# A change to a kernel

A Trainium2 kernel in Tile for eight cores. Each change is traced through the code before it is run; then its result is given, and at the end why.

## The inputs

From the reference program:

~~~python
D_MODEL = 1024
BATCH = 1
SEQ = 256
DEPTH = 1
MEM_LEN = 256
MEM_HEADS = 4
MEM_HEAD_DIM = D_MODEL // MEM_HEADS
A_HEADS = 8
A_HEAD_DIM = 64
A_WIDTH = A_HEADS * A_HEAD_DIM
MOBA_BLOCK = 256
MOBA_TOPK = 3
B_HEADS = 4
B_QK_DIM = 64
B_V_DIM = 2 * B_QK_DIM
B_QK_WIDTH = B_HEADS * 2 * B_QK_DIM
B_WIDTH = B_HEADS * B_V_DIM
MIX_WIDTH = A_WIDTH + B_WIDTH
IN_WIDTH = 3 * A_WIDTH + 2 * B_QK_WIDTH + B_WIDTH
IN_SPLITS = [A_WIDTH, 2 * A_WIDTH, 3 * A_WIDTH, 3 * A_WIDTH + B_QK_WIDTH, 3 * A_WIDTH + 2 * B_QK_WIDTH]
N_ATT_HEADS = A_HEADS + B_HEADS
REL_BUCKETS = 32
REL_MAX_DIST = 128
D_FF = -(-8 * D_MODEL // (3 * 256)) * 256
Q_BLOCK = 128
EPS = 1e-6
NEG_INF = -1e30
kernel_name = "hybrid_moba_diffattn_parallel_heads"
_drawn_inputs = setup_float32
def setup_float32(seed: int = 0) -> dict:
    key = jax.random.key(0)
    ks = jax.random.split(key, 24)
    f32 = jnp.float32
    def w(k, shape, fan_in):
        return jax.random.normal(k, shape, f32) * (fan_in ** -0.5)
    def gain(k, shape):
        return 1.0 + 0.02 * jax.random.normal(k, shape, f32)
    return {
        "x": jax.random.normal(ks[0], (BATCH, SEQ, D_MODEL), f32),
        "mem": jax.random.normal(ks[1], (BATCH, MEM_LEN, D_MODEL), f32),
        "mix_norm_g": gain(ks[2], (DEPTH, D_MODEL)),
        "w_in": w(ks[3], (DEPTH, D_MODEL, IN_WIDTH), D_MODEL),
        "moba_out_g": gain(ks[4], (DEPTH, A_WIDTH)),
        "diff_lambda": 0.1 * jax.random.normal(ks[5], (DEPTH, 4, B_QK_DIM), f32),
        "diff_subln_g": gain(ks[6], (DEPTH, B_V_DIM)),
        "w_out": w(ks[7], (DEPTH, MIX_WIDTH, D_MODEL), MIX_WIDTH),
        "rel_bias_table": 0.5 * jax.random.normal(ks[8], (REL_BUCKETS, N_ATT_HEADS), f32),
        "cross_norm_g": gain(ks[9], (DEPTH, D_MODEL)),
        "mem_norm_g": gain(ks[10], (DEPTH, D_MODEL)),
        "w_cq": w(ks[11], (DEPTH, D_MODEL, MEM_HEADS * MEM_HEAD_DIM), D_MODEL),
        "w_ck": w(ks[12], (DEPTH, D_MODEL, MEM_HEADS * MEM_HEAD_DIM), D_MODEL),
        "w_cv": w(ks[13], (DEPTH, D_MODEL, MEM_HEADS * MEM_HEAD_DIM), D_MODEL),
        "w_co": w(ks[14], (DEPTH, MEM_HEADS * MEM_HEAD_DIM, D_MODEL), MEM_HEADS * MEM_HEAD_DIM),
        "ffn_norm_g": gain(ks[15], (DEPTH, D_MODEL)),
        "w_gate": w(ks[16], (DEPTH, D_MODEL, D_FF), D_MODEL),
        "w_up": w(ks[17], (DEPTH, D_MODEL, D_FF), D_MODEL),
        "w_down": w(ks[18], (DEPTH, D_FF, D_MODEL), D_FF),
        "final_norm_g": gain(ks[19], (D_MODEL,)),
    }
def setup_float32(seed=0):
    import zlib
    import numpy as np
    out = dict(_drawn_inputs(seed))
    spreads = {}
    factors = {'moba_out_g': 5.146,
     'diff_subln_g': 5.799,
     'cross_norm_g': 8.0,
     'mem_norm_g': 8.0,
     'ffn_norm_g': 4.955,
     'final_norm_g': 2.853}
    for name, (base, spread) in spreads.items():
        noise = np.random.default_rng([zlib.crc32(name.encode()), seed]).standard_normal(out[name].shape)
        drawn = base * np.exp(spread * noise) if base else spread * noise
        out[name] = __import__('jax').numpy.asarray(drawn.astype(out[name].dtype))
    for name, factor in factors.items():
        out[name] = (out[name] * factor).astype(out[name].dtype)
    return out
def setup_inputs():
    return {k: jnp.asarray(v).astype(jnp.bfloat16) for k, v in setup_float32(0).items()}
~~~

## The kernel

This version passes the check below.

~~~python
import math
import ml_dtypes
import numpy as np
import concourse.bass as bass
from concourse import mybir
BF = mybir.dt.bfloat16
HF = mybir.dt.float16
F32 = mybir.dt.float32
Alu = mybir.AluOpType
Act = mybir.ActivationFunctionType
AX = mybir.AxisListType
ENG = mybir.EngineType
GROUPS = [list(range(8))]
ALL = ("core_a", "core_b", "hbm")
EPS = 1e-6
NEG = -1e30
LAMBDA_INIT = 0.8 - 0.6 * math.exp(0.0)
BUCKET_STARTS = list(range(17)) + [19, 21, 24, 27, 31, 35, 40, 46, 52, 59, 67, 77, 87, 99, 113]
FF = [(0, 128), (128, 128), (256, 96)]
def input_shard_spec():
    return {
        "w_in": (None, None, "hbm"),
        "moba_out_g": (None, ("core_a", "core_b")),
        "w_out": (None, None, ALL),
        "w_cq": (None, None, ("core_a", "core_b")),
        "w_ck": (None, None, ("core_a", "core_b")),
        "w_cv": (None, None, ("core_a", "core_b")),
        "w_co": (None, None, ALL),
        "cross_norm_g": (None, ALL),
        "ffn_norm_g": (None, ALL),
        "w_gate": (None, None, ALL),
        "w_up": (None, None, ALL),
        "w_down": (None, ALL, None),
    }
def _bucket_onehot():
    oh = np.zeros((33, 512), np.float32)
    for j in range(512):
        d = 255 - j
        if d < 0:
            oh[32, j] = 1.0
        else:
            oh[max(b for b, s in enumerate(BUCKET_STARTS) if d >= s), j] = 1.0
    return oh.astype(ml_dtypes.bfloat16)
def _identities():
    eye = np.eye(128, dtype=np.float32)
    return np.concatenate([eye, eye[::-1]], axis=1).astype(ml_dtypes.bfloat16)
def _row_group_ones():
    key = np.arange(128) // 4
    return (key[:, None] == key[None, :]).astype(np.float32)
def kernel(tc, ins, outs):
    nc = tc.nc
    c_ident = nc.inline_tensor(_identities(), name="c_ident")
    c_onehot = nc.inline_tensor(_bucket_onehot(), name="c_onehot")
    c_rows = nc.inline_tensor(_row_group_ones(), name="c_rows")
    w_in = ins["w_in"][0].rearrange("(k p) n -> p k n", p=128)
    def kpn(name):
        return ins[name][0].rearrange("(k p) n -> p k n", p=128)
    with (
        tc.sbuf_pool(name="sb", bufs=1) as sb,
        tc.psum_pool(name="ps", bufs=1) as ps,
    ):
        def tl(shape, dt, name):
            return sb.tile(shape, dt, name=name)
        def psf(name):
            return ps.tile([128, 512], F32, name=name, tag="mm", bufs=5)
        def psb(name, dt=HF):
            return ps.tile([128, 1024], dt, name=name, tag="tr", bufs=2)
        all1 = [tl([128, 8, 130], HF, f"all1{t}") for t in range(2)]
        all2 = tl([128, 8, 128], HF, "all2")
        sa2 = tl([128, 8, 2], F32, "sa2")
        all3 = [tl([128, 8, 128], HF, f"all3{j}") for j in range(2)]
        all4 = [tl([128, 8, 130], HF, f"all4{t}") for t in range(2)]
        red = tl([128, 8, 256], BF, "red")
        fin = tl([128, 8, 256], BF, "fin")
        shared = [*all1, all2, sa2, *all3, *all4, red, fin]
        with (
            tc.collective(replica_groups=GROUPS, sems=12, shared_outs=[a[:] for a in shared]) as cc,
            tc.manual_schedule(engines={ENG.PE, ENG.DVE, ENG.Activation, ENG.SP, ENG.Pool}),
            nc.allow_low_precision("row statistics travel as fp16 shares"),
        ):
            body(tc, nc, cc, sb, ps, tl, psf, psb, ins, outs, c_ident, c_onehot, c_rows, w_in, kpn,
                 all1, all2, sa2, all3, all4, red, fin)
def body(tc, nc, cc, sb, ps, tl, psf, psb, ins, outs, c_ident, c_onehot, c_rows, w_in, kpn,
         all1, all2, sa2, all3, all4, red, fin):
    sem_no = iter(range(12))
    def gather(dst, src, rearrange=None, sizes=None):
        sem = cc.sems[next(sem_no)]
        if rearrange is None:
            inc = cc.remote_dma_broadcast_einops(dst, src, remote_sem=sem, repeat="R p f -> S p R f")
        else:
            inc = cc.remote_dma_broadcast_einops(dst, src, remote_sem=sem, rearrange=rearrange, **({"sizes": sizes} if sizes else {}))
        cc.wait_inc(sem, inc, acquire=[dst])
    def after(inst, *others):
        for o in others:
            tc.add_manual_dep(inst.ins, o.ins.name,
                              mybir.DependencyInfo(mybir.DependencyClass.Sync, mybir.DependencyReason.DATA),
                              reason="keep this load behind the exchange")
    warm = tl([128, 512], BF, "warm")
    nc.vector.memset(warm[:], 0.0)
    tabt = tl([33, 12], BF, "tabt")
    nc.vector.memset(tabt[32:33, :], NEG)
    mh = tl([128, 2], F32, "mh")
    nc.vector.memset(mh[:], -0.5)
    epst = tl([128, 1], F32, "epst")
    nc.vector.memset(epst[:], EPS)
    scr = tl([128, 4], F32, "scr")
    def preload(func, i):
        nc.scalar.activation(scr[:, i:i + 1], epst[:], func)
    wup = ps.tile([128, 512], F32, name="wup", tag="wup", bufs=1)
    def warmup(n, cols=512):
        for i in range(n):
            nc.tensor.matmul(wup[:, 0:cols], warm[:, 0:128], warm[:, 0:cols], start=True, stop=True)
    xt = [tl([128, 1024], BF, f"xt{t}") for t in range(2)]
    idj = tl([128, 256], BF, "idj")
    ident, flip = idj[:, 0:128], idj[:, 128:256]
    onehot = tl([33, 512], BF, "onehot")
    grA = tl([8, 128], BF, "grA")
    nc.sync.dma_start(out=xt[0][:], in_=ins["x"][0, 0:128, :])
    nc.scalar.dma_start(out=idj[:], in_=c_ident[:, :])
    nc.scalar.dma_start(out=tabt[0:32, :], in_=ins["rel_bias_table"][:, :])
    nc.scalar.dma_start(out=xt[1][:], in_=ins["x"][0, 128:256, :])
    nc.scalar.dma_start(out=onehot[:], in_=c_onehot[:, :])
    preload(Act.Exp, 0)
    nc.gpsimd.dma_start(out=grA[:], in_=ins["mix_norm_g"][0].rearrange("(k p) -> k p", p=128))
    grB = tl([12, 128], BF, "grB")
    lamb = tl([128, 256], BF, "lamb")
    nc.gpsimd.dma_start(out=grB[4:12, :], in_=ins["mem_norm_g"][0].rearrange("(k p) -> k p", p=128))
    nc.gpsimd.dma_start(out=lamb[:], in_=ins["diff_lambda"].rearrange("o a b -> o (a b)").broadcast_to([128, 256]))
    nc.gpsimd.dma_start(out=grB[0:1, :], in_=ins["cross_norm_g"][:, :])
    nc.gpsimd.dma_start(out=grB[1:2, :], in_=ins["moba_out_g"][:, :])
    nc.gpsimd.dma_start(out=grB[2:3, :], in_=ins["diff_subln_g"][:, :])
    nc.gpsimd.dma_start(out=grB[3:4, :], in_=ins["ffn_norm_g"][:, :])
    pid_s = nc.sync.partition_id()
    pair_s = pid_s // 2
    wq, wk, wv = (tl([128, 8, 128], BF, n) for n in ("wq", "wk", "wv"))
    nc.sync.dma_start(out=wq[:], in_=w_in[:, :, bass.ds(pair_s * 128, 128)])
    nc.sync.dma_start(out=wk[:], in_=w_in[:, :, bass.ds(pair_s * 128 + 512, 128)])
    pid_v = nc.vector.partition_id()
    half_v = pid_v % 2
    pid_p = nc.tensor.partition_id()
    ones_h = tl([128, 128], HF, "ones_h")
    nc.vector.memset(ones_h[:], 1.0)
    zer = tl([128, 8], F32, "zer")
    nc.vector.memset(zer[:], 0.0)
    pay4 = [tl([128, 130], HF, f"pay4{t}") for t in range(2)]
    pay1 = [tl([128, 130], HF, f"pay1{t}") for t in range(2)]
    for t in range(2):
        nc.vector.memset(pay4[t][:, 129:130], 0.0)
        nc.vector.memset(pay1[t][:, 129:130], 0.0)
    kinds = tl([128, 2], F32, "kinds")
    nc.vector.memset(kinds[:, 0:1], 0.0)
    nc.vector.memset(kinds[:, 1:2], 1.0)
    kind = tl([128, 1], F32, "kind")
    nc.vector.tensor_copy(kind[:], kinds[:, bass.ds(half_v, 1)])
    mhk = tl([128, 1], F32, "mhk")
    nc.vector.tensor_scalar(mhk[:], kind[:], -0.5, None, op0=Alu.mult)
    nkind = tl([128, 1], F32, "nkind")
    nc.vector.tensor_scalar(nkind[:], kind[:], -1.0, 1.0, op0=Alu.mult, op1=Alu.add)
    def mean_of_shares(out, sa, name, eps=EPS):
        n = sa.shape[1]
        j8 = tl([128, n], F32, name)
        nc.vector.scalar_tensor_tensor(j8[:], sa, eps / n, zer[:, 0:n], op0=Alu.add, op1=Alu.add, accum_out=out)
    def two_norms(out, ss, name):
        v = tl([128, 2], F32, name)
        nc.vector.tensor_scalar(v[:, 0:1], ss[:, 0:1], EPS, None, op0=Alu.add)
        nc.vector.scalar_tensor_tensor(v[:, 1:2], ss[:, 1:2], EPS, ss[:, 2:3], op0=Alu.add, op1=Alu.add)
        nc.gpsimd.tensor_tensor(out, v[:], mh[:], op=Alu.pow)
    warmup(3)
    junk = tl([128, 1024], BF, "junk")
    junkv = tl([128, 512], F32, "junkv")
    ss1 = tl([128, 3], F32, "ss1")
    r1 = tl([128, 2], F32, "r1")
    nc.scalar.activation(junk[:], xt[0][:], Act.Square, scale=1.0 / 32, accum_out=ss1[:, 0:1])
    tabx = tl([33, 2, 4, 2], BF, "tabx")
    nc.vector.tensor_copy(tabx[:, :, :, 0], tabt[:, 0:8].rearrange("b (p m) -> b m p", m=2))
    nc.vector.tensor_copy(tabx[:, :, :, 1], tabt[:, 8:12].unsqueeze(1).broadcast_to([33, 2, 4]))
    tabs = tl([33, 2], BF, "tabs")
    nc.vector.tensor_copy(tabs[:].unsqueeze(2), tabx[:].rearrange("b m p k -> b m (p k)")[:, :, bass.ds(pid_v, 1)])
    def raw_transposes(src, tps, t):
        for k in range(8):
            nc.tensor.transpose(tps[k // 4][:, (k % 4) * 256 + t * 128:(k % 4) * 256 + (t + 1) * 128],
                                src[t][:, k * 128:(k + 1) * 128], ident)
    def evac_scaled(dst, tps, g, parts):
        for eng, kk, a, b in parts:
            v_ = tps[kk][:, a * 256:b * 256].rearrange("p (k q) -> p k q", q=256)
            if eng == "v":
                nc.vector.tensor_tensor(dst[:, kk * 4 + a:kk * 4 + b, :], v_,
                                        g[:, kk * 4 + a:kk * 4 + b].unsqueeze(2).broadcast_to([128, b - a, 256]), op=Alu.mult)
            else:
                for k in range(a, b):
                    nc.scalar.activation(dst[:, kk * 4 + k, :], tps[kk][:, k * 256:(k + 1) * 256], Act.Copy,
                                         scale=g[:, kk * 4 + k:kk * 4 + k + 1])
    xT = tl([128, 8, 256], HF, "xT")
    tps = [psb(f"xtp{kk}", BF) for kk in range(2)]
    raw_transposes(xt, tps, 0)
    bps = [psf(f"bps{i}") for i in range(2)]
    for i in range(2):
        nc.tensor.matmul(bps[i][0:2, 0:256], tabs[:], onehot[:, i * 256:(i + 1) * 256], start=True, stop=True)
    gpa = psf("gpa")
    nc.tensor.matmul(gpa[:, 0:8], grA[:], ident[0:8, 0:8], start=True, stop=True)
    raw_transposes(xt, tps, 1)
    brow = tl([2, 512], BF, "brow")
    nc.vector.tensor_copy(brow[:, 0:256], bps[0][0:2, 0:256])
    nc.scalar.copy(brow[:, 256:512], bps[1][0:2, 0:256])
    nc.vector.scalar_tensor_tensor(junkv[:], xt[1][:, 0:512], 1.0 / 1024, xt[1][:, 0:512], op0=Alu.mult, op1=Alu.mult, accum_out=ss1[:, 1:2])
    nc.scalar.activation(junk[:, 0:512], xt[1][:, 512:1024], Act.Square, scale=1.0 / 32, accum_out=ss1[:, 2:3])
    gA = tl([128, 8], F32, "gA")
    nc.vector.tensor_copy(gA[:], gpa[:, 0:8])
    lprod = tl([128, 2, 64], F32, "lprod")
    lv = lamb[:].rearrange("p (a b d) -> p a b d", a=2, b=2)
    nc.gpsimd.tensor_tensor(lprod[:], lv[:, :, 0, :], lv[:, :, 1, :], op=Alu.mult)
    two_norms(r1[:], ss1, "v_r1")
    evac_scaled(xT, tps, gA, [("v", 0, 0, 4), ("a", 1, 0, 4)])
    bias = [tl([128, 256], BF, f"bias{m}") for m in range(2)]
    for m in range(2):
        b0 = brow[m:m + 1, 0:384]
        nc.sync.dma_start(out=bias[m][:], in_=bass.AP(b0.tensor, b0.offset, [list(b0.ap[0]), [1, 128], [1, 256]]))
    nc.sync.dma_start(out=wv[:], in_=w_in[:, :, bass.ds(pair_s * 128 + 1024, 128)])
    wo = tl([128, 8, 128], BF, "wo")
    nc.sync.dma_start(out=wo[:], in_=kpn("w_out"))
    memt = [tl([128, 1024], BF, f"memt{t}") for t in range(2)]
    for t in range(2):
        nc.sync.dma_start(out=memt[t][:], in_=ins["mem"][0, t * 128:(t + 1) * 128, :])
    wck = tl([128, 8, 256], BF, "wck")
    nc.sync.dma_start(out=wck[:], in_=kpn("w_ck"))
    wcq = tl([128, 8, 256], BF, "wcq")
    nc.sync.dma_start(out=wcq[:, 0:4, :], in_=kpn("w_cq")[:, 0:4, :])
    r1dg = tl([128, 2, 128], HF, "r1dg")
    for t in range(2):
        nc.vector.tensor_scalar(r1dg[:, t, :], ident, r1[:, t:t + 1], None, op0=Alu.mult)
    lsum = tl([128, 2], F32, "lsum")
    nc.vector.reduce_sum(lsum[:], lprod[:], axis=AX.X)
    ident_h = tl([128, 128], HF, "ident_h")
    nc.vector.tensor_copy(ident_h[:], ident)
    warmup(3)
    p_q = psf("p_q")
    for k in range(8):
        nc.tensor.matmul(p_q[:, 0:256], wq[:, k, :], xT[:, k, :], start=(k == 0), stop=(k == 7))
    r1p = psf("r1p")
    nc.tensor.matmul(r1p[:, 0:256], ones_h[:], r1dg[:].rearrange("p t q -> p (t q)"), start=True, stop=True)
    r1b = tl([128, 256], F32, "r1b")
    nc.scalar.copy(r1b[:], r1p[:, 0:256])
    mixer = tl([128, 2, 2, 128], HF, "mixer")
    nc.gpsimd.tensor_copy(mixer[:, 0, 0, :], ident)
    nc.scalar.activation(mixer[:, 0, 1, :], ident, Act.Copy, scale=kind[:])
    lexp = tl([128, 2], F32, "lexp")
    nc.scalar.activation(lexp[:], lsum[:], Act.Exp)
    p_k = psf("p_k")
    for k in range(8):
        nc.tensor.matmul(p_k[:, 0:256], wk[:, k, :], xT[:, k, :], start=(k == 0), stop=(k == 7))
    gpb = psf("gpb")
    nc.tensor.matmul(gpb[:, 0:12], grB[:], ident[0:12, 0:12], start=True, stop=True)
    qT = tl([128, 256], HF, "qT")
    nc.vector.scalar_tensor_tensor(qT[:], p_q[:, 0:256], 0.125, r1b[:], op0=Alu.mult, op1=Alu.mult)
    kT = tl([128, 256], HF, "kT")
    nc.vector.tensor_tensor(kT[:], p_k[:, 0:256], r1b[:], op=Alu.mult)
    gB = tl([128, 12], F32, "gB")
    nc.vector.tensor_copy(gB[:], gpb[:, 0:12])
    g_cross, g_ffn, g_mem = gB[:, 0:1], gB[:, 3:4], gB[:, 4:12]
    nlam = tl([128, 1], F32, "nlam")
    nc.vector.scalar_tensor_tensor(nlam[:], lexp[:, 1:2], LAMBDA_INIT, lexp[:, 0:1], op0=Alu.subtract, op1=Alu.subtract)
    mix = tl([128, 2], F32, "mix")
    nc.vector.tensor_scalar(mix[:, 0:1], nlam[:], kind[:], None, op0=Alu.mult)
    nc.vector.tensor_scalar(mix[:, 1:2], nlam[:], kind[:], nkind[:], op0=Alu.mult, op1=Alu.add)
    for i in range(2):
        nc.scalar.activation(mixer[:, 1, i, :], ident, Act.Copy, scale=mix[:, i:i + 1])
    g_head = tl([128, 1], F32, "g_head")
    g_sub = tl([128, 1], F32, "g_sub")
    nc.gpsimd.tensor_scalar(g_sub[:], gB[:, 2:3], 1.0 - LAMBDA_INIT, kind[:], op0=Alu.mult, op1=Alu.mult)
    nc.gpsimd.tensor_scalar(g_head[:], gB[:, 1:2], nkind[:], g_sub[:], op0=Alu.mult, op1=Alu.add)
    units = [(m, t) for t in range(2) for m in range(2)]
    nmx = tl([128, 4], F32, "nmx")
    sm = tl([128, 4], F32, "sm")
    rs = tl([128, 4], F32, "rs")
    pr = tl([128, 4, 256], HF, "pr")
    dgs = tl([128, 4, 256], HF, "dgs")
    S = [psf(f"S{m}{t}") for m, t in units]
    for t in range(2):
        n = (t + 1) * 128
        for m in range(2):
            nc.tensor.matmul(S[2 * t + m][:, 0:n], qT[m * 64:(m + 1) * 64, t * 128:(t + 1) * 128], kT[m * 64:(m + 1) * 64, 0:n],
                             start=True, stop=False)
        for m in range(2):
            nc.tensor.matmul(S[2 * t + m][:, 0:n], flip, bias[m][:, 256 - n:256], start=False, stop=True)
    v = tl([128, 2, 128], HF, "v")
    p_v = psf("p_v")
    for t in range(2):
        for k in range(8):
            nc.tensor.matmul(p_v[:, t * 128:(t + 1) * 128], xT[:, k, t * 128:(t + 1) * 128], wv[:, k, :], start=(k == 0), stop=(k == 7))
    def softmax_rows(i, n):
        nc.vector.tensor_reduce(nmx[:, i:i + 1], S[i][:, 0:n], axis=AX.X, op=Alu.max, negate=True)
        nc.scalar.activation(pr[:, i, 0:n], S[i][:, 0:n], Act.Exp, bias=nmx[:, i:i + 1], accum_out=sm[:, i:i + 1])
    def mixers(t):
        nc.vector.reciprocal(rs[:, 2 * t:2 * t + 2], sm[:, 2 * t:2 * t + 2])
        for m in range(2):
            nc.vector.tensor_scalar(dgs[:, 2 * t + m, :], mixer[:, m, :, :].rearrange("p a b -> p (a b)"), rs[:, 2 * t + m:2 * t + m + 1], None, op0=Alu.mult)
    T = []
    def transposed(t):
        tT = psf(f"tT{t}")
        for kb in range(t + 1):
            for m in range(2):
                nc.tensor.matmul(tT[:, kb * 256:(kb + 1) * 256], pr[:, 2 * t + m, kb * 128:(kb + 1) * 128], dgs[:, 2 * t + m, :],
                                 start=(m == 0), stop=(m == 1))
        T.append(tl([128, t + 1, 2, 128], HF, f"T{t}"))
        return tT
    od = []
    def outputs(t):
        o_ = psf(f"od{t}")
        for i in range(2):
            for kb in range(t + 1):
                nc.tensor.matmul(o_[:, i * 64:(i + 1) * 64], T[t][:, kb, i, :], v[:, kb, i * 64:(i + 1) * 64], start=(kb == 0), stop=(kb == t))
        od.append(o_)
    ssd = tl([128, 2], F32, "ssd")
    vd = tl([128, 2], F32, "vd")
    rd = tl([128, 2], F32, "rd")
    odb = tl([128, 2, 128], HF, "odb")
    dgd = tl([128, 2, 128], HF, "dgd")
    def norms(t):
        c = slice(t, t + 1)
        nc.scalar.activation(junk[:, t * 128:(t + 1) * 128], od[t][:, 0:128], Act.Square, accum_out=ssd[:, c])
        nc.gpsimd.tensor_scalar(vd[:, c], ssd[:, c], 1.0 / 128, EPS, op0=Alu.mult, op1=Alu.add)
        nc.gpsimd.tensor_tensor(rd[:, c], vd[:, c], mhk[:], op=Alu.pow)
        nc.gpsimd.tensor_scalar(pay1[t][:, 128:129], ssd[:, c], 1.0 / 512, None, op0=Alu.mult)
    def send_heads(t):
        oT = psf(f"odT{t}")
        nc.tensor.matmul(oT[:, 0:128], odb[:, t, :], dgd[:, t, :], start=True, stop=True)
        e = nc.vector.tensor_scalar(pay1[t][:, 0:128], oT[:, 0:128], g_head[:], None, op0=Alu.mult)
        gather(all1[t][:], pay1[t][:])
        return e
    ssm = tl([128, 2, 2], F32, "ssm")
    def mem_squares(eng, t, i):
        half = memt[t][:, i * 512:(i + 1) * 512]
        if eng == "a":
            nc.scalar.activation(junk[:, i * 512:(i + 1) * 512], half, Act.Square, scale=1.0 / 32, accum_out=ssm[:, t, i:i + 1])
        else:
            nc.vector.scalar_tensor_tensor(junkv[:], half, 1.0 / 1024, half, op0=Alu.mult, op1=Alu.mult, accum_out=ssm[:, t, i:i + 1])
    softmax_rows(0, 128)
    softmax_rows(1, 128)
    softmax_rows(2, 256)
    softmax_rows(3, 256)
    mixers(0)
    nc.scalar.activation(v[:, 0, :], p_v[:, 0:128], Act.Copy, scale=r1[:, 0:1])
    tT0 = transposed(0)
    mixers(1)
    nc.scalar.copy(T[0][:].rearrange("p a b c -> p (a b c)"), tT0[:, 0:256])
    nc.scalar.activation(v[:, 1, :], p_v[:, 128:256], Act.Copy, scale=r1[:, 1:2])
    outputs(0)
    tT1 = transposed(1)
    norms(0)
    nc.vector.tensor_copy(odb[:, 0, :], od[0][:, 0:128])
    nc.vector.tensor_copy(T[1][:, 0, :, :].rearrange("p b c -> p (b c)"), tT1[:, 0:256])
    nc.scalar.copy(T[1][:, 1, :, :].rearrange("p b c -> p (b c)"), tT1[:, 256:512])
    nc.vector.tensor_scalar(dgd[:, 0, :], ident, rd[:, 0:1], None, op0=Alu.mult)
    warmup(1)
    outputs(1)
    norms(1)
    nc.vector.tensor_copy(odb[:, 1, :], od[1][:, 0:128])
    e1a = send_heads(0)
    mtps = [psb(f"mtp{kk}", BF) for kk in range(2)]
    raw_transposes(memt, mtps, 0)
    mem_squares("a", 0, 0)
    mem_squares("a", 0, 1)
    nc.vector.tensor_scalar(dgd[:, 1, :], ident, rd[:, 1:2], None, op0=Alu.mult)
    e1 = send_heads(1)
    after(nc.sync.dma_start(out=wcq[:, 4:8, :], in_=kpn("w_cq")[:, 4:8, :]), e1)
    wcv = tl([128, 8, 256], BF, "wcv")
    nc.sync.dma_start(out=wcv[:], in_=kpn("w_cv"))
    raw_transposes(memt, mtps, 1)
    mT = tl([128, 8, 256], HF, "mT")
    evac_scaled(mT, mtps, g_mem, [("v", 0, 0, 4), ("a", 1, 0, 4)])
    mem_squares("v", 1, 0)
    mem_squares("a", 1, 1)
    vm_ = tl([128, 2], F32, "vm_")
    rm = tl([128, 2], F32, "rm")
    nc.vector.scalar_tensor_tensor(vm_[:], ssm[:, :, 0], EPS, ssm[:, :, 1], op0=Alu.add, op1=Alu.add)
    warmup(2)
    pb = [psf(f"pb{t}") for t in range(2)]
    for t in range(2):
        nc.tensor.matmul(pb[t][:, 0:128], ident, xt[t][:, bass.ds(pid_p * 128, 128)], start=True, stop=False)
    pa = [psf(f"pa{t}") for t in range(2)]
    x1 = tl([128, 2, 128], HF, "x1")
    x1p = [psb(f"x1p{t}") for t in range(2)]
    pay2 = tl([128, 4, 2, 128], HF, "pay2")
    pas = tl([128, 256], F32, "pas")
    va = tl([128, 2], F32, "va")
    ra = tl([128, 2], F32, "ra")
    for t in range(2):
        for h in range(4):
            nc.tensor.matmul(pa[t][:, 0:128], all1[t][:, 2 * h, 0:128], wo[:, h, :], start=(h == 0), stop=(h == 3))
        for h in range(4):
            nc.tensor.matmul(pb[t][:, 0:128], all1[t][:, 2 * h + 1, 0:128], wo[:, 4 + h, :], start=False, stop=(h == 3))
        mean_of_shares(va[:, t:t + 1], all1[t][:, 0:8:2, 128], f"j8a{t}")
        nc.gpsimd.tensor_tensor(ra[:, t:t + 1], va[:, t:t + 1], mh[:, 0:1], op=Alu.pow)
        nc.scalar.copy(pas[:, t * 128:(t + 1) * 128], pa[t][:, 0:128])
    nc.gpsimd.tensor_tensor(rm[:], vm_[:], mh[:], op=Alu.pow)
    p_kc = psf("p_kc")
    def keys(j, ks=range(8)):
        for k in ks:
            nc.tensor.matmul(p_kc[:, j * 256:(j + 1) * 256], wck[:, k, j * 128:(j + 1) * 128], mT[:, k, :], start=(k == 0), stop=(k == 7))
    keys(0, range(2))
    for t in range(2):
        nc.vector.scalar_tensor_tensor(x1[:, t, :], pas[:, t * 128:(t + 1) * 128], ra[:, t:t + 1], pb[t][:, 0:128], op0=Alu.mult, op1=Alu.add)
        nc.tensor.transpose(x1p[t][:, 0:128], x1[:, t, :], ident_h[:])
    e2b = nc.scalar.activation(pay2[:, :, 0, :], x1p[0][:, 0:128].unsqueeze(1).broadcast_to([128, 4, 128]), Act.Copy, scale=g_cross)
    e2 = nc.vector.tensor_scalar(pay2[:, :, 1, :], x1p[1][:, 0:128].unsqueeze(1).broadcast_to([128, 4, 128]), g_cross, None, op0=Alu.mult)
    gather(all2[:], pay2[:].rearrange("p a b q -> p (a b) q"), rearrange="R p S f -> S p R f")
    sq2 = tl([128, 2], F32, "sq2")
    nc.scalar.activation(junk[:, 0:128], x1[:, 0, :], Act.Square, scale=0.5, accum_out=sq2[:, 0:1])
    nc.vector.scalar_tensor_tensor(junkv[:, 0:128], x1[:, 1, :], 0.25, x1[:, 1, :], op0=Alu.mult, op1=Alu.mult, accum_out=sq2[:, 1:2])
    gather(sa2[:], sq2[:])
    wco = tl([128, 4, 2, 128], BF, "wco")
    after(nc.sync.dma_start(out=wco[:], in_=ins["w_co"][0].rearrange("(h p j) n -> p h j n", p=128, j=2)), e2, e2b)
    wg = tl([128, 8, 352], BF, "wg")
    wu = tl([128, 8, 352], BF, "wu")
    nc.sync.dma_start(out=wg[:, 0:4, :], in_=kpn("w_gate")[:, 0:4, :])
    nc.sync.dma_start(out=wg[:, 4:8, :], in_=kpn("w_gate")[:, 4:8, :])
    keys(0, range(2, 8))
    keys(1)
    rmdg = tl([128, 2, 128], HF, "rmdg")
    for t in range(2):
        nc.vector.tensor_scalar(rmdg[:, t, :], ident, rm[:, t:t + 1], None, op0=Alu.mult)
    rmp = psf("rmp")
    nc.tensor.matmul(rmp[:, 0:256], ones_h[:], rmdg[:].rearrange("p t q -> p (t q)"), start=True, stop=True)
    rmb = tl([128, 256], F32, "rmb")
    nc.scalar.copy(rmb[:], rmp[:, 0:256])
    kc = tl([128, 2, 256], HF, "kc")
    nc.vector.tensor_tensor(kc[:], p_kc[:].rearrange("p (j m) -> p j m", j=2), rmb[:].unsqueeze(1).broadcast_to([128, 2, 256]), op=Alu.mult)
    vc = tl([128, 2, 256], HF, "vc")
    p_vc = [psf(f"p_vc{t}") for t in range(2)]
    def mem_values(t):
        for k in range(8):
            nc.tensor.matmul(p_vc[t][:, 0:256], mT[:, k, t * 128:(t + 1) * 128], wcv[:, k, :], start=(k == 0), stop=(k == 7))
        nc.scalar.activation(vc[:, t, :], p_vc[t][:, 0:256], Act.Copy, scale=rm[:, t:t + 1])
    mem_values(0)
    warmup(2)
    qc = tl([128, 2, 128], HF, "qc")
    p_qc = [psf(f"p_qc{j}") for j in range(2)]
    for j in range(2):
        for k in range(8):
            nc.tensor.matmul(p_qc[j][:, 0:128], wcq[:, k, j * 128:(j + 1) * 128], all2[:, k, :], start=(k == 0), stop=(k == 7))
        if j == 0:
            nc.scalar.copy(qc[:, 0, :], p_qc[0][:, 0:128])
        else:
            nc.vector.tensor_copy(qc[:, 1, :], p_qc[1][:, 0:128])
    sc = psf("sc")
    for j in range(2):
        nc.tensor.matmul(sc[:, 0:256], qc[:, j, :], kc[:, j, :], start=(j == 0), stop=(j == 1))
    v2 = tl([128, 1], F32, "v2")
    mean_of_shares(v2[:], sa2[:, :, bass.ds(half_v, 1)].rearrange("p r o -> p (r o)"), "j82", eps=256 * EPS)
    r2s = tl([128, 1], F32, "r2s")
    nc.gpsimd.tensor_tensor(r2s[:], v2[:], mh[:, 0:1], op=Alu.pow)
    nmc = tl([128, 1], F32, "nmc")
    nc.vector.tensor_reduce(nmc[:], sc[:, 0:256], axis=AX.X, op=Alu.max, negate=True)
    nms = tl([128, 1], F32, "nms")
    nc.vector.tensor_tensor(nms[:], nmc[:], r2s[:], op=Alu.mult)
    pc = tl([128, 256], HF, "pc")
    smc = tl([128, 1], F32, "smc")
    nc.scalar.activation(pc[:], sc[:, 0:256], Act.Exp, bias=nms[:], scale=r2s[:], accum_out=smc[:])
    mem_values(1)
    rsc = tl([128, 1], F32, "rsc")
    nc.vector.reciprocal(rsc[:], smc[:])
    dgc = tl([128, 128], HF, "dgc")
    nc.vector.tensor_scalar(dgc[:], ident, rsc[:], None, op0=Alu.mult)
    tC = psf("tC")
    for kb in range(2):
        nc.tensor.matmul(tC[:, kb * 128:(kb + 1) * 128], pc[:, kb * 128:(kb + 1) * 128], dgc[:], start=True, stop=True)
    pcT = tl([128, 2, 128], HF, "pcT")
    nc.vector.tensor_copy(pcT[:].rearrange("p a b -> p (a b)"), tC[:, 0:256])
    pay3 = [tl([128, 128], HF, f"pay3{j}") for j in range(2)]
    vcj = vc[:].rearrange("p t (d j) -> p t j d", j=2)
    ocs = [psf(f"oc{j}") for j in range(2)]
    for j in range(2):
        for kb in range(2):
            nc.tensor.matmul(ocs[j][:, 0:128], vcj[:, kb, j, :], pcT[:, kb, :], start=(kb == 0), stop=(kb == 1))
        if j == 0:
            nc.vector.tensor_copy(pay3[j][:], ocs[j][:, 0:128])
        else:
            e3 = nc.scalar.copy(pay3[j][:], ocs[j][:, 0:128])
        gather(all3[j][:], pay3[j][:])
    after(nc.sync.dma_start(out=wu[:, 0:4, :], in_=kpn("w_up")[:, 0:4, :]), e3)
    preload(Act.Silu, 1)
    px2 = [psf(f"px2{t}") for t in range(2)]
    for t in range(2):
        nc.tensor.matmul(px2[t][:, 0:128], ident_h[:], x1[:, t, :], start=True, stop=False)
    warmup(7)
    for j in range(2):
        for t in range(2):
            for h in range(4):
                nc.tensor.matmul(px2[t][:, 0:128], all3[j][:, 2 * h + t, :], wco[:, h, j, :],
                                 start=False, stop=(j == 1 and h == 3))
    x2 = tl([128, 2, 128], HF, "x2")
    x2p = [psb(f"x2p{t}") for t in range(2)]
    for t in range(2):
        nc.vector.tensor_copy(x2[:, t, :], px2[t][:, 0:128])
        nc.tensor.transpose(x2p[t][:, 0:128], x2[:, t, :], ident_h[:])
        nc.scalar.activation(junk[:, t * 128:(t + 1) * 128], px2[t][:, 0:128], Act.Square, scale=1.0 / 32,
                             accum_out=pay4[t][:, 128:129])
    for t in range(2):
        e4 = nc.vector.tensor_scalar(pay4[t][:, 0:128], x2p[t][:, 0:128], g_ffn, None, op0=Alu.mult)
        gather(all4[t][:], pay4[t][:])
    after(nc.sync.dma_start(out=wu[:, 4:8, :], in_=kpn("w_up")[:, 4:8, :]), e4)
    wdn = tl([128, 3, 1024], BF, "wdn")
    nc.sync.dma_start(out=wdn[:, 0:2, :], in_=ins["w_down"][0, 0:256, :].rearrange("(k p) n -> p k n", p=128))
    nc.sync.dma_start(out=wdn[0:96, 2, :], in_=ins["w_down"][0, 256:352, :])
    rowg = tl([128, 128], F32, "rowg")
    nc.sync.dma_start(out=rowg[:], in_=c_rows[:, :])
    g4 = tl([128, 256], BF, "g4")
    nc.sync.dma_start(out=g4[:], in_=ins["final_norm_g"].rearrange("(q f) -> q f", q=4).unsqueeze(0).broadcast_to([32, 4, 256]))
    warmup(5)
    hid = tl([128, 2, 352], BF, "hid")
    part = tl([128, 2, 1024], BF, "part")
    r3 = [tl([128, 1], F32, f"r3{t}") for t in range(2)]
    pgu = [[None, None], [None, None]]
    def gate_up(t, i):
        w = (wg, wu)[i]
        p = pgu[t][i] = psf(f"p{'gu'[i]}{t}")
        for k in range(8):
            nc.tensor.matmul(p[:, 0:352], all4[t][:, k, 0:128], w[:, k, :], start=(k == 0), stop=(k == 7))
    def norm3(t):
        v3 = tl([128, 1], F32, f"v3{t}")
        mean_of_shares(v3[:], all4[t][:, :, 128], f"j83{t}")
        nc.gpsimd.tensor_tensor(r3[t][:], v3[:], mh[:, 0:1], op=Alu.pow)
    def act(t):
        pg, pu = pgu[t]
        sg = tl([128, 352], F32, f"sg{t}")
        nc.scalar.activation(sg[:], pg[:, 0:352], Act.Silu, scale=r3[t][:])
        nc.vector.scalar_tensor_tensor(hid[:, t, :], pu[:, 0:352], r3[t][:], sg[:], op0=Alu.mult, op1=Alu.mult)
    hTs = []
    def flip_hidden(t):
        hp = psb(f"hp{t}", BF)
        for i, (f0, fn) in enumerate(FF):
            nc.tensor.transpose(hp[0:fn, i * 128:(i + 1) * 128], hid[:, t, f0:f0 + fn], ident)
        hT = tl([128, 3, 128], BF, f"hT{t}")
        nc.vector.tensor_copy(hT[:, 0:2, :].rearrange("p a b -> p (a b)"), hp[:, 0:256])
        nc.vector.tensor_copy(hT[0:96, 2, :], hp[0:96, 256:384])
        hTs.append(hT)
    pds = [[None, None], [None, None]]
    def down(t, n):
        pds[t][n] = psf(f"pd{t}{n}")
        for i, (f0, fn) in enumerate(FF):
            nc.tensor.matmul(pds[t][n][:], hTs[t][0:fn, i, :], wdn[0:fn, i, n * 512:(n + 1) * 512], start=(i == 0), stop=(i == 2))
    def send_partial(t):
        pd = pds[t]
        nc.vector.tensor_copy(part[:, t, 0:512], pd[0][:])
        nc.scalar.copy(part[:, t, 512:1024], pd[1][:])
        own = part[:, t, bass.ds(pid_v * 128, 128)]
        nc.vector.tensor_tensor(own, own, x2[:, t, :], op=Alu.add)
        gather(red[t * 64:(t + 1) * 64, :, :], part[:, t, :], rearrange="R (S a) (q f) -> S (a q) R f", sizes={"q": 4, "a": 16})
    norm3(0)
    gate_up(0, 0)
    gate_up(0, 1)
    act(0)
    norm3(1)
    gate_up(1, 0)
    flip_hidden(0)
    gate_up(1, 1)
    act(1)
    preload(Act.Abs_reciprocal_sqrt, 2)
    down(0, 0)
    flip_hidden(1)
    down(0, 1)
    send_partial(0)
    down(1, 0)
    down(1, 1)
    send_partial(1)
    o = outs[0][0].rearrange("(t s a) (q f) -> t (a q) s f", t=2, s=8, a=16, q=4)
    ss4 = tl([128, 1], F32, "ss4")
    r4 = tl([128, 1], F32, "r4")
    y = tl([128, 256], BF, "y")
    sl = [slice(0, 64), slice(64, 128)]
    x3s = []
    def fold(t):
        s = sl[t]
        x3 = psf(f"x3{t}")
        for r in range(8):
            nc.tensor.matmul(x3[s, 0:256], ident[s, s], red[s, r, :], start=(r == 0), stop=(r == 7))
        x3s.append(x3)
    def finish(t):
        s = sl[t]
        x3 = x3s[t]
        nc.scalar.activation(junk[s, 0:256], x3[s, 0:256], Act.Square, scale=1.0 / 32, accum_out=ss4[s, :])
        ssr = psf(f"ssr{t}")
        nc.tensor.matmul(ssr[s, 0:1], rowg[s, s], ss4[s, :], start=True, stop=True)
        nc.scalar.activation(r4[s, :], ssr[s, 0:1], Act.Abs_reciprocal_sqrt, bias=epst[s, :])
        nc.vector.scalar_tensor_tensor(y[s, :], x3[s, 0:256], r4[s, :], g4[s, :], op0=Alu.mult, op1=Alu.mult)
        gather(fin[s, :, :], y[s, :])
    fold(0)
    warmup(2)
    finish(0)
    fold(1)
    finish(1)
    for t in range(2):
        nc.sync.dma_start(out=o[t], in_=fin[t * 64:(t + 1) * 64, :, :])
~~~

## The check

Each version is built for the chip and then run in the instruction-level simulator with its race detector on. The run must end, and the outputs must be finite and agree with the reference within bounds. A version can fail by a data race, a semaphore race, a deadlock, NaN or inf, wrong values, a read of memory that it has not written, or a refusal by the build. The simulator fills memory that was never written with NaN and refuses most reads of bytes that still belong to an earlier tile. Tile gives a tile its slot at its first write; tiles of one tag take their slots in the order in which the code first writes them, while other ready work may be reordered; a deadlock over slots is found when the kernel is built.

## Change 1, to the kernel above

~~~diff
--- before.py
+++ after.py
@@ -117,8 +117,8 @@
     grA = tl([8, 128], BF, "grA")
     nc.sync.dma_start(out=xt[0][:], in_=ins["x"][0, 0:128, :])
     nc.scalar.dma_start(out=idj[:], in_=c_ident[:, :])
+    nc.sync.dma_start(out=xt[1][:], in_=ins["x"][0, 128:256, :])
     nc.scalar.dma_start(out=tabt[0:32, :], in_=ins["rel_bias_table"][:, :])
-    nc.scalar.dma_start(out=xt[1][:], in_=ins["x"][0, 128:256, :])
     nc.scalar.dma_start(out=onehot[:], in_=c_onehot[:, :])
     preload(Act.Exp, 0)
     nc.gpsimd.dma_start(out=grA[:], in_=ins["mix_norm_g"][0].rearrange("(k p) -> k p", p=128))
@@ -252,11 +252,6 @@
     nc.tensor.matmul(gpb[:, 0:12], grB[:], ident[0:12, 0:12], start=True, stop=True)
     qT = tl([128, 256], HF, "qT")
     nc.vector.scalar_tensor_tensor(qT[:], p_q[:, 0:256], 0.125, r1b[:], op0=Alu.mult, op1=Alu.mult)
-    kT = tl([128, 256], HF, "kT")
-    nc.vector.tensor_tensor(kT[:], p_k[:, 0:256], r1b[:], op=Alu.mult)
-    gB = tl([128, 12], F32, "gB")
-    nc.vector.tensor_copy(gB[:], gpb[:, 0:12])
-    g_cross, g_ffn, g_mem = gB[:, 0:1], gB[:, 3:4], gB[:, 4:12]
     nlam = tl([128, 1], F32, "nlam")
     nc.vector.scalar_tensor_tensor(nlam[:], lexp[:, 1:2], LAMBDA_INIT, lexp[:, 0:1], op0=Alu.subtract, op1=Alu.subtract)
     mix = tl([128, 2], F32, "mix")
@@ -264,6 +259,11 @@
     nc.vector.tensor_scalar(mix[:, 1:2], nlam[:], kind[:], nkind[:], op0=Alu.mult, op1=Alu.add)
     for i in range(2):
         nc.scalar.activation(mixer[:, 1, i, :], ident, Act.Copy, scale=mix[:, i:i + 1])
+    kT = tl([128, 256], HF, "kT")
+    nc.vector.tensor_tensor(kT[:], p_k[:, 0:256], r1b[:], op=Alu.mult)
+    gB = tl([128, 12], F32, "gB")
+    nc.vector.tensor_copy(gB[:], gpb[:, 0:12])
+    g_cross, g_ffn, g_mem = gB[:, 0:1], gB[:, 3:4], gB[:, 4:12]
     g_head = tl([128, 1], F32, "g_head")
     g_sub = tl([128, 1], F32, "g_sub")
     nc.gpsimd.tensor_scalar(g_sub[:], gB[:, 2:3], 1.0 - LAMBDA_INIT, kind[:], op0=Alu.mult, op1=Alu.mult)
@@ -311,19 +311,17 @@
                 nc.tensor.matmul(o_[:, i * 64:(i + 1) * 64], T[t][:, kb, i, :], v[:, kb, i * 64:(i + 1) * 64], start=(kb == 0), stop=(kb == t))
         od.append(o_)
     ssd = tl([128, 2], F32, "ssd")
-    vd = tl([128, 2], F32, "vd")
     rd = tl([128, 2], F32, "rd")
-    odb = tl([128, 2, 128], HF, "odb")
-    dgd = tl([128, 2, 128], HF, "dgd")
+    odn = tl([128, 2, 128], HF, "odn")
     def norms(t):
         c = slice(t, t + 1)
-        nc.scalar.activation(junk[:, t * 128:(t + 1) * 128], od[t][:, 0:128], Act.Square, accum_out=ssd[:, c])
-        nc.gpsimd.tensor_scalar(vd[:, c], ssd[:, c], 1.0 / 128, EPS, op0=Alu.mult, op1=Alu.add)
-        nc.gpsimd.tensor_tensor(rd[:, c], vd[:, c], mhk[:], op=Alu.pow)
-        nc.gpsimd.tensor_scalar(pay1[t][:, 128:129], ssd[:, c], 1.0 / 512, None, op0=Alu.mult)
+        nc.scalar.activation(junk[:, t * 128:(t + 1) * 128], od[t][:, 0:128], Act.Square, scale=128 ** -0.5, accum_out=ssd[:, c])
+        nc.gpsimd.scalar_tensor_tensor(rd[:, c], ssd[:, c], EPS, mhk[:], op0=Alu.add, op1=Alu.pow)
+        nc.gpsimd.tensor_scalar(pay1[t][:, 128:129], ssd[:, c], 0.25, None, op0=Alu.mult)
     def send_heads(t):
-        oT = psf(f"odT{t}")
-        nc.tensor.matmul(oT[:, 0:128], odb[:, t, :], dgd[:, t, :], start=True, stop=True)
+        nc.vector.tensor_scalar(odn[:, t, :], od[t][:, 0:128], rd[:, t:t + 1], None, op0=Alu.mult)
+        oT = psb(f"odT{t}")
+        nc.tensor.transpose(oT[:, 0:128], odn[:, t, :], ident_h[:])
         e = nc.vector.tensor_scalar(pay1[t][:, 0:128], oT[:, 0:128], g_head[:], None, op0=Alu.mult)
         gather(all1[t][:], pay1[t][:])
         return e
@@ -347,32 +345,26 @@
     outputs(0)
     tT1 = transposed(1)
     norms(0)
-    nc.vector.tensor_copy(odb[:, 0, :], od[0][:, 0:128])
     nc.vector.tensor_copy(T[1][:, 0, :, :].rearrange("p b c -> p (b c)"), tT1[:, 0:256])
     nc.scalar.copy(T[1][:, 1, :, :].rearrange("p b c -> p (b c)"), tT1[:, 256:512])
-    nc.vector.tensor_scalar(dgd[:, 0, :], ident, rd[:, 0:1], None, op0=Alu.mult)
     warmup(1)
     outputs(1)
     norms(1)
-    nc.vector.tensor_copy(odb[:, 1, :], od[1][:, 0:128])
     e1a = send_heads(0)
-    mtps = [psb(f"mtp{kk}", BF) for kk in range(2)]
-    raw_transposes(memt, mtps, 0)
-    mem_squares("a", 0, 0)
-    mem_squares("a", 0, 1)
-    nc.vector.tensor_scalar(dgd[:, 1, :], ident, rd[:, 1:2], None, op0=Alu.mult)
+    for t, i in ((0, 0), (0, 1), (1, 0)):
+        mem_squares("a", t, i)
+    warmup(2, 256)
     e1 = send_heads(1)
     after(nc.sync.dma_start(out=wcq[:, 4:8, :], in_=kpn("w_cq")[:, 4:8, :]), e1)
     wcv = tl([128, 8, 256], BF, "wcv")
     nc.sync.dma_start(out=wcv[:], in_=kpn("w_cv"))
-    raw_transposes(memt, mtps, 1)
+    mtps = [psb(f"mtp{kk}", BF) for kk in range(2)]
+    for t in range(2):
+        raw_transposes(memt, mtps, t)
     mT = tl([128, 8, 256], HF, "mT")
     evac_scaled(mT, mtps, g_mem, [("v", 0, 0, 4), ("a", 1, 0, 4)])
-    mem_squares("v", 1, 0)
-    mem_squares("a", 1, 1)
     vm_ = tl([128, 2], F32, "vm_")
     rm = tl([128, 2], F32, "rm")
-    nc.vector.scalar_tensor_tensor(vm_[:], ssm[:, :, 0], EPS, ssm[:, :, 1], op0=Alu.add, op1=Alu.add)
     warmup(2)
     pb = [psf(f"pb{t}") for t in range(2)]
     for t in range(2):
@@ -392,7 +384,8 @@
         mean_of_shares(va[:, t:t + 1], all1[t][:, 0:8:2, 128], f"j8a{t}")
         nc.gpsimd.tensor_tensor(ra[:, t:t + 1], va[:, t:t + 1], mh[:, 0:1], op=Alu.pow)
         nc.scalar.copy(pas[:, t * 128:(t + 1) * 128], pa[t][:, 0:128])
-    nc.gpsimd.tensor_tensor(rm[:], vm_[:], mh[:], op=Alu.pow)
+        if t == 0:
+            mem_squares("v", 1, 1)
     p_kc = psf("p_kc")
     def keys(j, ks=range(8)):
         for k in ks:
@@ -401,6 +394,8 @@
     for t in range(2):
         nc.vector.scalar_tensor_tensor(x1[:, t, :], pas[:, t * 128:(t + 1) * 128], ra[:, t:t + 1], pb[t][:, 0:128], op0=Alu.mult, op1=Alu.add)
         nc.tensor.transpose(x1p[t][:, 0:128], x1[:, t, :], ident_h[:])
+    nc.vector.scalar_tensor_tensor(vm_[:], ssm[:, :, 0], EPS, ssm[:, :, 1], op0=Alu.add, op1=Alu.add)
+    nc.gpsimd.tensor_tensor(rm[:], vm_[:], mh[:], op=Alu.pow)
     e2b = nc.scalar.activation(pay2[:, :, 0, :], x1p[0][:, 0:128].unsqueeze(1).broadcast_to([128, 4, 128]), Act.Copy, scale=g_cross)
     e2 = nc.vector.tensor_scalar(pay2[:, :, 1, :], x1p[1][:, 0:128].unsqueeze(1).broadcast_to([128, 4, 128]), g_cross, None, op0=Alu.mult)
     gather(all2[:], pay2[:].rearrange("p a b q -> p (a b) q"), rearrange="R p S f -> S p R f")
~~~

### Trace

1. The diff, in order.
 - The `xt[1]` load moves from the ACT queue to SP, after `xt[0]`.
 - `kT`, `gB` and the three `g_` names move below `nlam`, `mix` and the second `mixer` half.
 - `vd`, `odb` and `dgd` go and `odn` [128,2,128] fp16 comes. `norms` puts the scale in the Square and uses one Pool `scalar_tensor_tensor`.
 - `send_heads` scales `od` into `odn` and transposes into `odT{t}`, now tag "tr" (2 banks) instead of "mm" (5).
 - The `odb` copies and `dgd` builds go. Memory squares (0,0), (0,1), (1,0) run on ACT before `send_heads(1)`, with `warmup(2, 256)`. `mtps` and its transposes move behind `send_heads(1)`.
 - Square (1,1) goes to DVE inside the `t == 0` trip. `vm_` and `rm` move behind the `x1` loop.

2. The first load. Does a reader of `xt[1]` lose its wait? The readers are `raw_transposes(xt, tps, 1)`, the two square halves and the `pb` matmuls. All name the same tile, so their dependency follows the tile's writer, whichever queue issues it. SP has no wait before this DMA. Closed.

3. The move of `kT` and `gB`. Is there a cycle? DVE now runs `qT`, `nlam`, `mix`, `kT`, `gB`.
 - `nlam` waits for `lexp` on ACT. reaches it after `r1b`, which needs `r1p` on PE, and after its first `mixer` piece. `lexp` needs `lsum`, earlier on DVE.
 - PE has issued `p_q`, `r1p`, `p_k` and `gpb` with no need of `mix`.
 - The `mixer[:, 1, i, :]` writes on ACT wait only for `mix`, which does not wait for `kT`.
 The chain is acyclic. `g_sub` and `g_head` read `gB` after its new write. `g_mem` and `g_cross` are used much later. Nothing between names them.

4. Tag "mm" around there. The allocations run `bps0`, `bps1`, `gpa`, `p_q`, `r1p`, then `p_k` and `gpb` in freed banks, then S0 to S3 and `p_v`. S0 needs `kT` anyway. The five tiles S0 to S3 and `p_v` need both `p_k` and `gpb` released, by `kT` and `gB` on DVE. Those wait for neither S nor `p_v`, so the slots come free.

5. The norm arithmetic. Old: ssd = sum, vd = sum/128 + EPS, share = sum/512. New: the scale 128 ** -0.5 is squared, so ssd = sum/128. `(ssd + EPS) pow mhk` gives the same `rd`. The share is 0.25 · sum/128 = sum/512, equal. For kind 0, `mhk` is 0 and the power is 1, as before. For kind 1 it is -0.5.

6. The Pool operand check. `nc.gpsimd.scalar_tensor_tensor(rd[:, c], ssd[:, c], EPS, mhk[:], op0=Alu.add, op1=Alu.pow)` has three SBUF operands of [128,1] fp32, with none in PSUM. Pow already runs on Pool in `tensor_tensor`. Whether Pool carries this three-operand form is the question. The Trainium skill does not say either way; its GPSIMD page describes software kernels per opcode and lists no ban. The printed lines show no refusal, so this stays a small residue.

7. `ssd` crosses from ACT to Pool through Tile's dependency. The Pool op reads partitions on the same core that owns them, and `rd` is then read by DVE across a tracked edge. `pay1[t][:, 128:129]` is still written before the gather, and column 129 by the early memset. Columns 0:128 come from `e`. All 130 columns have writers.

8. The transposition. Old: odb.T @ diag(rd), a transposed scaled product. New: od·rd per row, then a transpose. Rows are queries and `rd` is per query, so the result is the same. `odn` is fp16, `ident_h` is fp16 and `psb` defaults to fp16. The PSUM page of the Trainium skill says that a transpose writes the input dtype, two 2-byte slots per word. Here 128 elements at unit step from an aligned start form 64 whole words, so each lands in place. DVE reads just columns 0:128, all written. `ident_h` is copied well before. Magnitude after normalisation is at most about sqrt(128) for kind 1, which is safe in fp16.

9. Tag "tr". The first writes are xtp0, xtp1, odT0, odT1, mtp0, mtp1, x1p0, x1p1.
 - odT0 waits for xtp0's evacuation, done before `p_q`.
 - odT1 takes xtp1's bank.
 - mtp0 takes the bank that DVE's `pay1[0]` scale releases, mtp1 that of `pay1[1]`.
 - x1p0 and x1p1 wait for `evac_scaled(mT, ...)`.
 Would leaving `mtps` in the old place have mattered? It has moved behind odT1, so odT1 never waits for a bank whose reader comes later in DVE order. Both DVE reads precede the `mT` evacuation. No cycle.

10. Tag "mm" without odT. The order is tT0, od0, tT1, od1, pb0, pb1, pa0, pa1, p_kc, rmp. With S0 to S3 and p_v first, pb0 can take p_v's bank, pb1 tT0's, pa0 od0's, pa1 tT1's and p_kc od1's. `od[0]` now lives until the `odn` scale of trip 0 and `od[1]` until that of trip 1. Both lie on DVE ahead of anything that needs pa or p_kc. rmp waits for a pa or pb bank, released by the `pas` copies and `x1`. Both ACT and DVE reach those.

11. PE and DVE around `send_heads(0)`. DVE waits for `rd[:, 0:1]` from Pool, which waits for ACT's Square of od0. ACT runs that before the T[1] half copy. PE needs T[1] for `outputs(1)` and reaches odT0 afterwards. DVE's T[1] copy stands before its `odn` op, so nothing blocks. ACT's Square and DVE's scale both read the od bank. Tile serialises a same-bank pair, and `rd` also orders them.

12. Memory squares. `ssm` cells: (0,0), (0,1), (1,0) on ACT and (1,1) on DVE in trip t = 0, so all four are written once. `vm_` comes after all of them and `rm` after `vm_`, both ahead of `rmdg` and `mem_values`. The loop scratch is `junkv[128,512]` for DVE and `junk` halves for ACT, tracked by Tile. `memt` is only read. The Pool order ra0, ra1, rm has no consumer of `rm` in between.

13. Leftover names. `vd`, `odb` and `dgd` have no remaining use. `warmup(2, 256)` uses its own `wup` bank and the zeroed `warm`. The number and order of gathers are unchanged, so the semaphore indices still match. SBUF shrinks.

14. Forecast. No ordering, slot or value fault was found. The riskiest new access is odT in tag "tr", closed by the moved `mtps` allocation and by `pay1`'s read preceding it. The only residue is the Pool three-operand form, a possible build refusal. A pass is expected.

Verdict before the run: it passes the check (chance of passing: 84 in 100).

### Result

The version was refused by the build.

~~~text
ValueError: I-374: Engine Pool is invalid for TensorScalarPtr instruction. Must be DVE. A scalar_tensor_tensor runs only on the Vector engine (DVE), and the compiler refuses the program. Use nc.vector.scalar_tensor_tensor
~~~

## Trying a fix

The message refuses engine Pool for a TensorScalarPtr instruction and names scalar_tensor_tensor as running only on DVE. Change 1 brought in the only such Pool call, `nc.gpsimd.scalar_tensor_tensor(rd[:, c], ssd[:, c], EPS, mhk[:], op0=Alu.add, op1=Alu.pow)` in `norms`, the form that step 6 left open. All other printed scalar_tensor_tensor calls are on `nc.vector`. The repair has to supply (ssd + EPS) to the power `mhk` with forms that Pool takes. The kernel before the change used a Pool `tensor_scalar` into `vd` and a Pool `tensor_tensor` with `Alu.pow`, and both built. Since the Square now delivers sum/128, the first needs only the addition of EPS. Moving the line to DVE would rest on a DVE pow that no printed line shows.

~~~diff
--- before.py
+++ after.py
@@ -312,4 +312,5 @@
         od.append(o_)
     ssd = tl([128, 2], F32, "ssd")
+    vd = tl([128, 2], F32, "vd")
     rd = tl([128, 2], F32, "rd")
     odn = tl([128, 2, 128], HF, "odn")
@@ -317,5 +318,6 @@
         c = slice(t, t + 1)
         nc.scalar.activation(junk[:, t * 128:(t + 1) * 128], od[t][:, 0:128], Act.Square, scale=128 ** -0.5, accum_out=ssd[:, c])
-        nc.gpsimd.scalar_tensor_tensor(rd[:, c], ssd[:, c], EPS, mhk[:], op0=Alu.add, op1=Alu.pow)
+        nc.gpsimd.tensor_scalar(vd[:, c], ssd[:, c], EPS, None, op0=Alu.add)
+        nc.gpsimd.tensor_tensor(rd[:, c], vd[:, c], mhk[:], op=Alu.pow)
         nc.gpsimd.tensor_scalar(pay1[t][:, 128:129], ssd[:, c], 0.25, None, op0=Alu.mult)
     def send_heads(t):
~~~

Both Pool forms built in the kernel before the change, so this refusal should go. `vd` adds 8 bytes of data per partition, while the removed `odb` and `dgd` leave more room than `odn` takes. The arithmetic equals the old sum/128 + EPS and power. The added dependency runs from Pool to Pool on the same partitions. The refusal kept the moved `mtps`, the transposes in tag "tr" and the new square order from being run; their slot orders recount without a cycle. Chance of passing: 88 in 100.

The patched version passed the check.

The run confirms that the split removes the refusal and that the rest of change 1 passes the check; the patched version was not run on a chip. The patch cures the fault for the check. It gives up only the fusion of the add and the power into one Pool instruction. The addition of EPS could stand on DVE instead, as in `two_norms`, with a crossing from DVE to Pool.

## Why change 1 failed

The rule that decides the case comes from the builder's message: this instruction form belongs to the Vector engine alone. Operand memory, shape and dtype do not enter into it; the [128, 1] fp32 slices in SBUF are no fault. Before the change these lines were protected because the add and the power stood in two separate instructions, each of a form that the builder takes on Pool.

On a chip. The build refuses this version, so no program exists and nothing reaches a chip.

The trace in hindsight. Step 6 went wrong. It quoted the right line, checked memory and shape, and then leaned on the absence of a ban: "The printed lines show no refusal". It raised whether Pool carries this form, but its only support was `pow` on Pool in `tensor_tensor`, which does not carry over to another instruction form. Step 14 kept the point as a residue, yet forecast a pass.

The printed code gave a warning, though no proof. In the passing kernel Pool has only `tensor_tensor`, `tensor_scalar` and `tensor_copy` as compute. `two_norms` even makes its adds in two DVE instructions and only the `pow` on Pool, in a third. The fused line therefore had no precedent on its engine anywhere in the file.

The order and slot steps have no bearing on the refusal. Step 9, on the banks that `mtp0` and `mtp1` take, agrees with the code, and the patched version passed with that order.

To carry over. When a change fuses operations on Pool, check the engine of the instruction form itself as well as its ALU operation and operands: by the builder's message a `scalar_tensor_tensor` runs only on the Vector engine.
